# A change to a kernel

A Trainium2 kernel in Tile. Each change is traced through the code before it is run; then its result is given, and at the end why.

## The inputs

From the reference program:

~~~python
D_MODEL = 1024
BATCH = 1
SEQ = 1024
DEPTH = 2
GRID_W = 64
CTX_LEN = 256
HEAD_DIM = 64
GLA_HEADS = 4
NA_HEADS = 6
SWA_HEADS = 6
SWA_KV_HEADS = 2
GLA_W = GLA_HEADS * HEAD_DIM
NA_W = NA_HEADS * HEAD_DIM
SWA_W = SWA_HEADS * HEAD_DIM
SWA_KV_W = SWA_KV_HEADS * HEAD_DIM
MIX_WIDTH = GLA_W + NA_W + SWA_W
GLA_RANK = 16
GLA_TAU = 16.0
GLA_CHUNK = 64
NA_KH = 8
NA_KW = 16
NA_QW = 16
NA_CB = NA_KW + NA_QW
SWA_WINDOW = 128
SWA_BLOCK = 128
ROPE_THETA = 10000.0
NORM_EPS = 1e-6
D_FF = -(-8 * D_MODEL // (3 * 256)) * 256
IN_SPLITS = (GLA_W, GLA_W, GLA_W, GLA_W, GLA_RANK, GLA_RANK, NA_W, NA_W, NA_W, SWA_W, SWA_KV_W, SWA_KV_W)
IN_WIDTH = sum(IN_SPLITS)
kernel_name = 'hybrid_parallel_head_groups_dit'
_drawn_inputs = setup_inputs
def setup_inputs(seed: int = 0) -> dict:
    key = jax.random.key(seed)
    ks = jax.random.split(key, 24)
    f32 = jnp.float32
    D = D_MODEL
    def nrm(k, shape, s):
        return jax.random.normal(k, shape, f32) * s
    return {
        'x': nrm(ks[0], (BATCH, SEQ, D), 1.0),
        'c': nrm(ks[1], (BATCH, D), 1.0),
        'ctx': nrm(ks[2], (BATCH, CTX_LEN, D), 1.0),
        'c_ctx': nrm(ks[3], (D,), 1.0),
        'w_mod': nrm(ks[4], (DEPTH, D, 6 * D), 0.5 * D ** -0.5),
        'b_mod': nrm(ks[5], (DEPTH, 6 * D), 0.02),
        'norm_mix': 1.0 + nrm(ks[6], (DEPTH, D), 0.05),
        'norm_ffn': 1.0 + nrm(ks[7], (DEPTH, D), 0.05),
        'w_in': nrm(ks[8], (DEPTH, D, IN_WIDTH), D ** -0.5),
        'gla_wa2_f': nrm(ks[9], (DEPTH, GLA_RANK, GLA_W), GLA_RANK ** -0.5),
        'gla_ba_f': nrm(ks[10], (DEPTH, GLA_W), 0.5),
        'gla_wa2_b': nrm(ks[11], (DEPTH, GLA_RANK, GLA_W), GLA_RANK ** -0.5),
        'gla_ba_b': nrm(ks[12], (DEPTH, GLA_W), 0.5),
        'gla_norm': 1.0 + nrm(ks[13], (DEPTH, GLA_W), 0.05),
        'na_rpb': nrm(ks[14], (DEPTH, NA_HEADS, 2 * NA_KH - 1, 2 * NA_KW - 1), 0.1),
        'swa_sink': nrm(ks[15], (DEPTH, SWA_HEADS), 0.5),
        'w_out': nrm(ks[16], (DEPTH, MIX_WIDTH, D), MIX_WIDTH ** -0.5),
        'w_gate': nrm(ks[17], (DEPTH, D, D_FF), D ** -0.5),
        'w_up': nrm(ks[18], (DEPTH, D, D_FF), D ** -0.5),
        'w_down': nrm(ks[19], (DEPTH, D_FF, D), D_FF ** -0.5),
        'final_norm': 1.0 + nrm(ks[20], (D,), 0.05),
    }
def setup_inputs(seed=0):
    import zlib
    import numpy as np
    out = dict(_drawn_inputs(seed))
    spreads = {}
    factors = {'norm_mix': 3.772,
     'gla_wa2_f': 3.36,
     'gla_wa2_b': 3.295,
     'gla_norm': 7.884,
     'na_rpb': 8.0,
     'swa_sink': 8.0,
     'norm_ffn': 6.167}
    for name, (base, spread) in spreads.items():
        noise = np.random.default_rng([zlib.crc32(name.encode()), seed]).standard_normal(out[name].shape)
        drawn = base * np.exp(spread * noise) if base else spread * noise
        out[name] = jnp.asarray(drawn.astype(out[name].dtype))
    for name, factor in factors.items():
        out[name] = (out[name] * factor).astype(out[name].dtype)
    return out
~~~

## The kernel

This version passes the check below. Parts that the changes do not touch are left out, as marked.

~~~python
import math
from contextlib import ExitStack
import numpy as np
import concourse.bass as bass
import concourse.tile as tile
from concourse import mybir
from concourse.masks import make_identity
from concourse._compat import with_exitstack
F32 = mybir.dt.float32
F32R = mybir.dt.float32r
I32 = mybir.dt.int32
AF = mybir.ActivationFunctionType
ALU = mybir.AluOpType
AX = mybir.AxisListType
PSUM = bass.MemoryType.PSUM
DRAM = bass.MemoryType.DRAM
D = 1024
KD = 8
T = 1024
C = 256
N = T + C
DEPTH = 2
FF = 2816
NF = FF // 128
EPS = 1e-6
BIG = 1e30
B0, B1, BC = (0, 512), (512, 512), (1024, 256)
KR = (4, 16)
RP_H, RP_W = 23, 63
def host_constants():
# ... lines 31 to 52 left out
    s64, c64 = np.arange(64)[:, None], np.arange(64)[None, :]
    tri = np.zeros((2, 128, 128), f)
    for d in range(2):
        m = (s64 <= c64) if d == 0 else (s64 >= c64)
        for b in range(2):
            tri[d, 64 * b:64 * b + 64, 64 * b:64 * b + 64] = m
    bones = np.zeros((128, 2), f)
    bones[:64, 0] = 1.0 / 64
    bones[64:, 1] = 1.0 / 64
    sel = np.zeros((128, 4), f)
    for j in range(4):
        sel[32 * j, j] = 1.0
    zsel = np.zeros((112, 2), f)
    for b in (0, 56):
        zsel[b:b + 32, 0] = 1.0
# ... lines 68 to 70 left out
    return {
        "rope": np.ascontiguousarray(rope, f),
        "swam": swam,
        "nam": nam.reshape(2, 128, 1152),
        "tri": tri,
        "bones": bones,
        "zsel": zsel,
        "sel": sel,
    }
@with_exitstack
def hybrid_layers(ctx: ExitStack, tc: tile.TileContext, A, K, out):
    nc = tc.nc
    V, S, G, PE, SY = nc.vector, nc.scalar, nc.gpsimd, nc.tensor, nc.sync
    cst = ctx.enter_context(tc.tile_pool(name="cst", bufs=1))
    big = ctx.enter_context(tc.tile_pool(name="big", bufs=1))
    wp = ctx.enter_context(tc.tile_pool(name="wp", bufs=1))
    wk = ctx.enter_context(tc.tile_pool(name="wk", bufs=1))
    sm = ctx.enter_context(tc.tile_pool(name="sm", bufs=8))
    ps = ctx.enter_context(tc.tile_pool(name="ps", bufs=1, space=PSUM))
    dr = ctx.enter_context(tc.tile_pool(name="dr", bufs=1, space=DRAM))
    uid = [0]
    def nm(s):
        uid[0] += 1
        return f"{s}_{uid[0]}"
    def t_h(s, dt=F32R):
        return big.tile([128, N], dt, tag="h", name=nm(s), bufs=16)
    def t_s(s, dt=F32):
        return big.tile([128, N], dt, tag="s5", name=nm(s), bufs=9)
    def t_w2(s, shape=(128, 512), dt=F32):
        return wk.tile(list(shape), dt, tag="w2", name=nm(s), bufs=6)
    def t_ev(s):
        return wk.tile([128, 512], F32, tag="ev", name=nm(s), bufs=2)
    def t_p(s):
        return wk.tile([128, 640], F32, tag="p5", name=nm(s), bufs=4)
    def p_a(s):
        return ps.tile([128, 512], F32, tag="pa", name=nm(s), bufs=2)
    def p_b(s):
        return ps.tile([128, 512], F32, tag="pb", name=nm(s), bufs=3)
    def p_c(s):
        return ps.tile([128, 512], F32, tag="pc", name=nm(s), bufs=3)
    turn = [0]
    def either(f, g, s):
        turn[0] ^= 1
        return (f if turn[0] else g)(s)
    def small(s, w=1):
        return sm.tile([128, w], F32, tag=f"s{w}", name=nm(s), bufs=7)
    ident = cst.tile([128, 128], F32, name="ident")
    make_identity(nc, ident)
    ones = cst.tile([128, 128], F32, name="ones")
    G.memset(ones, 1.0)
    epsb = cst.tile([128, 1], F32, name="epsb")
    G.memset(epsb, EPS)
    rows = t_w2("rows", (128, 128))
    bmrows = t_w2("bmrows", (128, 128))
    G.memset(rows, 0.0)
# ... lines 126 to 134 left out
    pv = cst.tile([128, 64], F32, name="pv")
    bmT = cst.tile([128, 96], F32, name="bmT")
# ... lines 137 to 139 left out
    sT = cst.tile([128, KD, 32], F32, name="sT")
    G.memset(sT, 0.0)
    S.activation(sT[:, :, 0:2].rearrange("p k v -> p v k"), pp[:, 0:16].rearrange("p (v k) -> p v k", k=8), AF.Silu)
    V.tensor_copy(pv, pp[:, 0:64])
    V.tensor_copy(bmT, pp[:, 128:224])
    swam = cst.tile([128, 384], F32, name="swam")
    bones = cst.tile([128, 2], F32, name="bones")
    tri = cst.tile([128, 2, 128], F32, name="tri")
    zsel = cst.tile([112, 2], F32, name="zsel")
    sel = cst.tile([128, 4], F32, name="sel")
    SY.dma_start(sel, K["sel"])
    def load_constants():
        SY.dma_start(swam, K["swam"])
        SY.dma_start(bones, K["bones"])
        SY.dma_start(tri, K["tri"].rearrange("d p c -> p d c"))
        SY.dma_start(zsel, K["zsel"])
    modT = [cst.tile([128, 2, 48], F32, name=f"modT{l}") for l in range(DEPTH)]
    av = [cst.tile([128, 2, 2, 8], F32, name=f"av{l}") for l in range(DEPTH)]
    zs = [cst.tile([128, 112], F32, name=f"zs{i}") for i in range(2)]
# ... lines 159 to 162 left out
    fq = cst.tile([128, 40], F32, name="fq")
    wz = [None] * DEPTH
    nsink = [cst.tile([128, 6], F32, name=f"nsink{l}") for l in range(DEPTH)]
    qsc = cst.tile([128, 1], F32, name="qsc")
    G.memset(qsc[0:64], -0.125)
    G.memset(qsc[64:128], 1.0)
    xD = [dr.tile([128, KD, N], F32, name=f"xD{l}") for l in range(DEPTH)]
    yD = [[dr.tile([D, n], F32, name=f"yD{l}_{o}") for (o, n) in (B0, B1, BC)] for l in range(DEPTH)]
    vswD = [dr.tile([N, 128], F32, name=f"vswD{l}") for l in range(DEPTH)]
    vcD = [dr.tile([C, 384], F32, name=f"vcD{l}") for l in range(DEPTH)]
    vD = [dr.tile([T, 384], F32, name=f"vD{l}") for l in range(DEPTH)]
    naD = [[dr.tile([128, N], F32, name=f"naD{l}_{i}") for i in range(6)] for l in range(DEPTH)]
    swD = [[dr.tile([128, N], F32, name=f"swD{l}_{i}") for i in range(4)] for l in range(DEPTH)]
    sgD = [[dr.tile([128, N], F32, name=f"sgD{l}_{i}") for i in range(2)] for l in range(DEPTH)]
    laD = [[dr.tile([128, N], F32, name=f"laD{l}_{i}") for i in range(4)] for l in range(DEPTH)]
    rpD = [dr.tile([6, RP_H, RP_W], F32, name=f"rpD{l}") for l in range(DEPTH)]
    def t_raw(name, shape, dt=F32):
        return wp.tile(shape, dt, tag="wr", name=nm(name), bufs=2)
    def run(gen):
        for _ in gen:
            pass
    def merge(a, b, na, nb, drain=True):
        live = [True, True]
        while live[0] or (drain and live[1]):
            for i, (g, n) in enumerate(((a, na), (b, nb))):
                for _ in range(n):
                    if live[i]:
                        try:
                            r = next(g)
                        except StopIteration:
                            live[i] = False
                            break
                        yield r
    def seq(*gens):
        for g in gens:
            yield from g
    def split(raw, name, shape):
        h = wp.tile(shape, F32R, tag="wh", name=nm(name + "h"), bufs=4)
        S.activation(h, raw, AF.Copy)
        l = wp.tile(shape, F32R, tag="wl", name=nm(name + "l"), bufs=4)
        V.tensor_tensor(l, raw, h.bitcast(F32), ALU.subtract)
        return h, l
    def wcols(w, c0):
        r = t_raw("wr", [128, KD, 128])
        SY.dma_start(r, w[:, c0:c0 + 128].rearrange("(k p) f -> p k f", p=128))
        return split(r, "wc", [128, KD, 128])
    def wtok(w, pieces):
        width = sum(n for _, n in pieces)
        res = []
        for q in range(4):
            r = t_raw("wt", [128, 2, width])
            o = 0
            for c0, n in pieces:
                SY.dma_start(r[:, :, o:o + n],
                             w[256 * q:256 * q + 256, c0:c0 + n].rearrange("(k p) f -> p k f", p=128))
                o += n
            res.append(split(r, "wt", [128, 2, width]))
        return res
    def mod_vectors(l, w):
        for v in range(2):
            V.scalar_tensor_tensor(av[l][:, w, v], modT[l][:, v, 24 * w + 8:24 * w + 16], 1.0,
                                   pv[:, 16 + 16 * w + 8 * l:24 + 16 * w + 8 * l], ALU.add, ALU.mult)
    def modulation_first(l):
        acc = p_a("mod")
        for k in range(KD):
            ws = []
            for hf in range(2):
                r = t_h("wm", F32)
                (SY if hf else S).dma_start(r[:, 0:1024], A["w_mod"][l, k * 128:(k + 1) * 128,
                                                                     hf * 1024:hf * 1024 + 1024])
                ws.append(r)
            for j in range(4):
                PE.matmul(acc[32 * j:32 * j + 32, :], sT[:, k, :], ws[j // 2][:, (j % 2) * 512:(j % 2) * 512 + 512],
                          start=(k == 0), stop=(k == KD - 1), tile_position=(0, 32 * j))
        ev = t_w2("mev")
        V.tensor_copy(ev, acc)
        tp = p_a("modt")
        for i in range(4):
            PE.transpose(tp[:, i * 128:(i + 1) * 128], ev[:, i * 128:(i + 1) * 128], ident)
        for v in range(2):
            V.tensor_tensor(
                modT[l][:, v, 0:16].rearrange("p (j i) -> p j i", i=4),
                tp.rearrange("p (i j r) -> p j i r", i=4, r=32)[:, :, :, v],
                bmT[:, 48 * l:48 * l + 16].rearrange("p (j i) -> p j i", i=4),
                ALU.add)
        mod_vectors(l, 0)
    def modulation(l, u0, u1, alloc, bank):
        for u in range(u0, u1):
            mac = wk.tile([128, 128], F32, tag="mac", name=nm("mac"), bufs=1)
            for q in range(4):
                r = alloc()
                rv = r.rearrange("p (k f) -> p k f", k=2)
                SY.dma_start(rv, A["w_mod"][l, 256 * q:256 * q + 256, 512 * u:512 * u + 512]
                             .rearrange("(k p) f -> p k f", p=128))
                acc = bank("mod")
                for k in range(2):
                    for j in range(4):
                        PE.matmul(acc[32 * j:32 * j + 32, 0:128], sT[:, 2 * q + k, :], rv[:, k, 128 * j:128 * j + 128],
                                  start=(k == 0), stop=(k == 1), tile_position=(0, 32 * j))
                if q == 0:
                    V.tensor_copy(mac, acc[:, 0:128])
                else:
                    V.tensor_tensor(mac, mac, acc[:, 0:128], ALU.add)
                yield
            tp = bank("modt")
            PE.transpose(tp[:, 0:128], mac, ident)
            for v in range(2):
                V.tensor_tensor(modT[l][:, v, 4 * u:4 * u + 4],
                                tp[:, 0:128].rearrange("p (j r) -> p j r", r=32)[:, :, v],
                                bmT[:, 48 * l + 4 * u:48 * l + 4 * u + 4], ALU.add)
            if u == 3 or u == 9:
                mod_vectors(l, u // 6)
            yield
    def sumsq(x, o, n):
        ss = t_w2("ss")
        S.activation(ss[:, :n], x[0][:, o:o + n], AF.Square)
        for k in range(1, KD):
            sq = t_w2("sq")
            S.activation(sq[:, :n], x[k][:, o:o + n], AF.Square)
            V.tensor_tensor(ss[:, :n], ss[:, :n], sq[:, :n], ALU.add)
        return ss
    def rstd_block(x, o, n):
        ss = sumsq(x, o, n)
        m = n // 4
        pb = p_b("ssb")
        for j in range(n // 128):
            PE.matmul(pb[32 * j:32 * j + 32, 0:128], ones[:, 0:32], ss[:, 128 * j:128 * j + 128], start=True, stop=True,
                      tile_position=(0, 32 * j))
        rq = t_w2("rq", (128, 128))
        S.activation(rq[:m], pb[:m, 0:128], AF.Sqrt, bias=epsb[:m], scale=1.0 / D)
        V.reciprocal(rq[:m], rq[:m])
        pr = p_b("rsb")
        nt = n // 128
        rs = t_w2("rs")
        V.tensor_tensor(rs[:m, :n].rearrange("p (j t) -> p j t", t=128),
                        rq[:m].unsqueeze(1).to_broadcast([m, nt, 128]),
                        sel[:m, :nt].unsqueeze(2).to_broadcast([m, nt, 128]), ALU.mult)
        PE.matmul(pr[:, :n], ones[:m, :], rs[:m, :n], start=True, stop=True)
        rs = t_w2("rs")
        S.activation(rs[:, :n], pr[:, :n], AF.Copy)
        return rs
    def norm_block(l, which, x, hh, hl, blk):
        o, n = blk
        v = 1 if o == 1024 else 0
        rs = rstd_block(x, o, n)
        for k in range(KD):
            t = t_w2("nt")
            (G if k % 2 else V).tensor_tensor(t[:, :n], x[k][:, o:o + n], rs[:, :n], ALU.mult)
            a = av[l][:, which, v, k:k + 1]
            b = modT[l][:, v, 24 * which + k:24 * which + k + 1]
            V.tensor_scalar(t[:, :n], t[:, :n], a, b, ALU.mult, ALU.add)
            S.activation(hh[k][:, o:o + n], t[:, :n], AF.Copy)
            V.tensor_tensor(hl[k][:, o:o + n], t[:, :n], hh[k][:, o:o + n].bitcast(F32), ALU.subtract)
            yield
    def proj_T(w, hh, hl, blk, pt):
        o, n = blk
        wh, wl = w
        for k in range(KD):
            for i, (a, b) in enumerate(((wh, hh), (wh, hl), (wl, hh))):
                PE.matmul(pt[:, :n], a[:, k, :], b[k][:, o:o + n],
                          start=(k == 0 and i == 0), stop=(k == KD - 1 and i == 2))
    def proj_tok(ws, hh, hl, t, pt, c0, n):
        for k in range(KD):
            wh, wl = ws[k // 2]
            for i, (a, b) in enumerate(((hh, wh), (hh, wl), (hl, wh))):
                PE.matmul(pt[:, :n], a[k][:, t * 128:(t + 1) * 128], b[:, k % 2, c0:c0 + n],
                          start=(k == 0 and i == 0), stop=(k == KD - 1 and i == 2))
    blkidx = {0: 0, 512: 1, 1024: 2}
    def rev(t, off, dims):
        return bass.AP(tensor=t.tensor, offset=t.offset + off, ap=[list(t.ap[0])] + dims)
    def prep(l):
        raw = t_raw("wzr", [112, 4, 128])
        G.memset(raw, 0.0)
        for d, (w2, b2) in enumerate((("gla_wa2_f", "gla_ba_f"), ("gla_wa2_b", "gla_ba_b"))):
            b = 56 * d
            rv = raw.rearrange("r (p d) c -> r d p c", d=2)
            for r in range(3):
                SY.dma_start(rv[b + 16 * r:b + 16 * r + 16, d], A[w2][l].rearrange("r (p c) -> r p c", c=128))
            for r in range(2):
                SY.dma_start(rv[b + 48 + r:b + 49 + r, d],
                             A[b2][l].rearrange("(o p c) -> o p c", o=1, c=128))
        rf = raw.rearrange("r a b -> r (a b)")
        wz[l] = cst.tile([112, 4, 128], F32R, tag="wz", name=nm("wz"))
        hi = t_w2("wzh", (112, 512), F32R)
        V.tensor_copy(hi, rf)
        lo = t_w2("wzl", (112, 512))
        V.tensor_tensor(lo, rf, hi.bitcast(F32), ALU.subtract)
        V.tensor_scalar(lo, lo, zsel[:, 1:2], None, ALU.mult)
        V.scalar_tensor_tensor(wz[l].rearrange("r a b -> r (a b)"), hi.bitcast(F32), zsel[:, 0:1], lo,
                               ALU.mult, ALU.add)
        SY.dma_start(nsink[l], A["swa_sink"][l:l + 1, :].broadcast_to([128, 6]))
        V.tensor_scalar(nsink[l], nsink[l], -1.0, None, ALU.mult)
        z = t_w2("rz", (6, RP_H * 21))
        G.memset(z, 0.0)
        zv = rpD[l].rearrange("h a b -> h (a b)").rearrange("h (t f) -> h t f", t=3)
        for i in range(3):
            SY.dma_start(zv[:, i], z)
        rb = t_w2("rb", (6, 465))
        SY.dma_start(rb, A["na_rpb"][l].rearrange("h a b -> h (a b)"))
        rv = t_w2("rv", (6, 465))
        V.tensor_scalar(rv, rev(rb, 464, [[-1, 465]]), -1.0, None, ALU.mult)
        SY.dma_start(rpD[l][:, 4:19, 16:47], rv.rearrange("h (a b) -> h a b", b=31))
    def gla(l, hh, hl, ctx_out):
# ... lines 366 to 368 left out
        blks = (BC, B0, B1)
        def vtile(t):
            return vt[t // 5][:, (t % 5) * 256:(t % 5) * 256 + 256]
        def gproj(items, put, with_ctx=True):
            w = [wcols(w_in, c0) for c0, _ in items]
            for blk in blks:
                for i, (c0, ctx_too) in enumerate(items):
                    if blk is BC and not (ctx_too or with_ctx):
                        continue
                    pt = either(p_a, p_c, "gp")
                    proj_T(w[i], hh, hl, blk, pt)
                    put(i, blk, pt)
                    yield
        kT, qT = [t_s("gk"), t_s("gk")], [t_s("gq"), t_s("gq")]
        dsts = [kT[0], qT[0], kT[1], qT[1]]
        def put_qk(i, blk, pt):
            o, n = blk
            S.activation(dsts[i][:, o:o + n], pt[:, :n], AF.Copy)
        def put_g(i, blk, pt):
            o, n = blk
            ev = t_ev("gg")
            S.activation(ev[:, :n], pt[:, :n], AF.Silu)
            SY.dma_start(sgD[l][i][:, o:o + n], ev[:, :n])
# ... lines 392 to 429 left out
        def chain():
            state = [[None, None], [None, None]]
            for d, blk, visit in ((0, BC, 0), (1, BC, 1), (0, B0, 0), (1, B1, 0), (0, B1, 1), (1, B0, 1)):
                for p in range(2):
                    state[p][d] = yield from gla_block(l, p, d, blk, visit, qT[p], kT[p], oT[p], vtile,
                                                       state[p][d], ctx_out or blk is not BC)
        def finish():
            fb = blks if ctx_out else blks[1:]
            pb = p_b("gms")
            for p in range(2):
                for o, n in fb:
                    sq = t_w2("osq")
                    S.activation(sq[:, :n], oT[p][:, o:o + n], AF.Square)
                    for j in range(n // 128):
                        c = 2 * (10 * p + o // 128 + j)
                        PE.matmul(pb[:, c:c + 2], sq[:, 128 * j:128 * j + 128], bones, start=True, stop=True)
            if not ctx_out:
                V.memset(pb[:, 16:20], 1.0)
            S.activation(fq[:, 0:36 + 4 * ctx_out], pb[:, 0:36 + 4 * ctx_out], AF.Sqrt, bias=epsb)
            V.reciprocal(fq[:, 0:36 + 4 * ctx_out], fq[:, 0:36 + 4 * ctx_out])
            for p in range(2):
                gn = pv[:, 56 + 2 * l + p:57 + 2 * l + p]
                for o, n in fb:
                    nt, c = n // 128, 2 * (10 * p + o // 128)
                    sg = t_w2("sg")
                    SY.dma_start(sg[:, :n], sgD[l][p][:, o:o + n])
                    bc = t_w2("bc")
                    V.tensor_copy(bc[:, :n].rearrange("p (j c) -> p j c", c=64),
                                  fq[:, c:c + 2 * nt].unsqueeze(2).to_broadcast([128, 2 * nt, 64]))
                    tp = p_c("fqt")
# ... lines 460 to 467 left out
    def gla_block(l, p, d, blk, visit, qT, kT, oT, vtile, st_in, full):
        o, n = blk
        nt, nch = n // 128, n // 64
# ... lines 471 to 493 left out
        tp = p_b("ket")
# ... lines 495 to 499 left out
        def csv(c):
            return cs[c % 2][:, (c // 2) * 64:(c // 2) * 64 + 64]
# ... lines 502 to 510 left out
        sx = wk.tile([128, 7, 64], F32, tag="sx", name=nm("sx"), bufs=2)
        st_out = wk.tile([128, 64], F32, tag="gst", name=nm("gst"), bufs=6)
# ... lines 513 to 562 left out
    def swa_proj(l, hh, hl, ctx_out):
        w_in = A["w_in"][l]
        for g in range(2):
            ws = wtok(w_in, ((2208 + 192 * g, 192), (2592 + 64 * g, 64), (2720 + 64 * g, 64)))
            for o, n in (BC, B0, B1):
                sts = []
                for j in range(n // 128):
# ... lines 570 to 579 left out
                    if o < 1024:
                        m4 = tm[:, 0:256].rearrange("p (h a c) -> p h a c", a=2, c=32)
                        rt = wk.tile([128, 96], F32, tag="rt", name=nm("rt"), bufs=2)
# ... lines 583 to 596 left out
                for i in range(2):
# ... lines 598 to 605 left out
                    SY.dma_start(swD[l][2 * g + i][:, o:o + n], ev[:, :n])
    def nv_proj(l, hh, hl):
        w_in = A["w_in"][l]
        ws = wtok(w_in, ((1824, 384),))
        for t in range(10):
            pt = p_a("nvp")
            proj_tok(ws, hh, hl, t, pt, 0, 384)
            ev = t_ev("nvev")
            S.activation(ev[:, :384], pt[:, :384], AF.Copy)
            dst = vD[l][t * 128:(t + 1) * 128, :] if t < 8 else vcD[l][(t - 8) * 128:(t - 7) * 128, :]
            SY.dma_start(dst, ev[:, :384])
            yield
    def nqk_proj(l, hh, hl, ctx_out):
        w_in = A["w_in"][l]
        for p in range(3):
            for qk in range(2):
                w = wcols(w_in, 1056 + 384 * qk + 128 * p)
                for blk in (BC, B0, B1):
# ... lines 624 to 635 left out
                    yield
    def load_dup(src, r0, nn):
        r = t_s("raw")
        for i in range(2):
            SY.dma_start(r[64 * i:64 * i + 64, 0:nn], src[r0:r0 + 64, 0:nn])
        return r
    def make_q(src, r0, nn, alloc):
        r = load_dup(src, r0, nn)
        q = alloc("q", F32R)
        S.activation(q[:, 0:nn], r[:, 0:nn], AF.Copy)
        G.tensor_tensor(q[64:128, 0:nn], r[64:128, 0:nn], q[64:128, 0:nn].bitcast(F32), ALU.subtract)
        return q
    def make_k(src, r0, alloc):
        r = load_dup(src, r0, N)
        k1, k2 = alloc("k1", F32R), alloc("k2", F32R)
        S.activation(k1, r, AF.Copy)
        G.tensor_tensor(k2[0:64], r[0:64], k1[0:64].bitcast(F32), ALU.subtract)
        return k1, k2
    def qk(dst, q, k, qs, ks):
        PE.matmul(dst, qs(q), ks(k[0]), start=True, stop=False)
        PE.matmul(dst, qs(q)[0:64], ks(k[1])[0:64], start=False, stop=True)
    def softmax_pair(nl, emit_loc, emit_ctx, bias, nsk, rr):
        m = small("m", 2)
        sc = p_c("sc")
        pr = [t_p("P") if nsk is not None else wp.tile([128, 640], F32, tag=w, name=nm("P"), bufs=4)
# ... lines 661 to 672 left out
        for i in range(2):
            P = pr[i][:, 0:nl + 256]
# ... lines 675 to 682 left out
    flip = [0]
    def evac(dst, src):
        flip[0] ^= 1
        if flip[0]:
            V.tensor_copy(dst, src)
        else:
            S.activation(dst, src, AF.Copy)
    def pv_pair(pr, nck, vfun, op, bank):
        c = 0
        while c < nck:
# ... lines 693 to 708 left out
            c += w
    def normalised(op, rr, nt, grid=False):
        bc = t_w2("bc")
        n = 128 * nt
# ... lines 713 to 718 left out
        dst, num, den = ys[:, :n], op[:, :n], rt[:, :n]
# ... lines 720 to 725 left out
    def pipeline(tiles):
        before = None
        for scores, values in tiles:
            scores()
            if before:
                before()
            before = values
            yield
        before()
    def swa_mix(l, ctx_out):
        nn = N if ctx_out else T
        vsw = t_s("vsw")
        SY.dma_start(vsw.rearrange("p (t e) -> p t e", e=128), vswD[l].rearrange("(t p) e -> p t e", p=128))
        ks = [make_k(swD[l][2 * g + 1], 64, t_s) for g in range(2)]
        def tile(pair, qs, nsk, b, i, jt, nt, box):
            lo, hi = (max(i - 1, 0), min(i + 2, 8)) if i < 8 else (0, 0)
            m0 = 128 * (lo - i + 1) if i < 8 else 0
            cks = list(range(lo, hi)) + [8, 9]
            nl = 128 * (hi - lo)
            def qsl(x):
                return x[:, i * 128:(i + 1) * 128]
            def scores():
                if jt == 0:
                    box["rr"] = small("rr", 8)
                box[jt] = softmax_pair(
                    nl,
                    lambda a, dst: qk(dst, qs[a], ks[pair[a][0]], qsl, lambda x: x[:, lo * 128:hi * 128]),
                    lambda a, dst: qk(dst, qs[a], ks[pair[a][0]], qsl, lambda x: x[:, T:N]),
                    lambda a: swam[:, m0:m0 + nl], nsk, box["rr"][:, 2 * jt:2 * jt + 2])
            def vf(a, c):
                o = cks[c] * 128 + 64 * pair[a][0]
                return vsw[:, o:o + 64]
            def values():
                if jt == 0:
                    box["op"] = p_b("swo")
                op = box["op"]
                pv_pair(box[jt], len(cks), vf, op[:, 128 * jt:128 * jt + 128], p_b)
                if jt == nt - 1:
                    ys = normalised(op, box["rr"], nt)
                    for a in range(2):
                        r0 = 640 + 64 * (3 * pair[a][0] + pair[a][1])
                        SY.dma_start(yD[l][b][r0:r0 + 64, :], ys[64 * a:64 * a + 64, :128 * nt])
            return scores, values
        def tiles():
            for pair in (((0, 0), (0, 1)), ((1, 0), (1, 1)), ((0, 2), (1, 2))):
                qs = [make_q(swD[l][2 * g + j // 2], 64 * (j % 2), nn, t_s) for g, j in pair]
                h0, h1 = [3 * g + j for g, j in pair]
                nsk = rev(nsink[l], h0, [[h1 - h0, 2]])
                for b, grp in enumerate(((0, 1, 2, 3), (4, 5, 6, 7), (8, 9))[:3 if ctx_out else 2]):
                    box = {}
                    for jt, i in enumerate(grp):
                        yield tile(pair, qs, nsk, b, i, jt, len(grp), box)
        return pipeline(tiles())
    CS = (0, 8, 24, 32)
    PAT = (0, 1, 1, 2)
    PCOL = (16, 8, 0)
    def na_mix(l, ctx_out):
        nn = N if ctx_out else T
        vctx = t_s("vctx")
        SY.dma_start(vctx[:, 0:768].rearrange("p (t e) -> p t e", e=384), vcD[l].rearrange("(t p) e -> p t e", p=128))
        def tile(p, qs, ks, half, n, nt, gms, vw, box):
            ctx_tile = half == 2
            def qsl(x):
                o = T + 128 * n if ctx_tile else (4 * half + n) * 128
                return x[:, o:o + 128]
            def ksl(x):
                return x[:, 0:T].rearrange("p (r c) -> p r c", c=64)[:, 4 * half:4 * half + 12, CS[n]:CS[n] + 32]
            def scores():
                if n == 0:
                    box["rr"] = small("rr", 8)
                box[n] = softmax_pair(
                    0 if ctx_tile else 384,
                    lambda j, dst: qk(dst, qs[j], ks[j], qsl, ksl),
                    lambda j, dst: qk(dst, qs[j], ks[j], qsl, lambda x: x[:, T:N]),
                    lambda j: gms[j][:, PAT[n] * 384:(PAT[n] + 1) * 384],
                    None, box["rr"][:, 2 * n:2 * n + 2])
            def vf(a, c):
                if c < 3 and not ctx_tile:
                    o = ((n % 2) * 4 + half + c) * 128 + 64 * a
                    return vw[n // 2][:, o:o + 64]
                o = (c if ctx_tile else c - 3) * 384 + 128 * p + 64 * a
                return vctx[:, o:o + 64]
            def values():
                if n == 0:
                    box["op"] = p_b("nao")
                op = box["op"]
                pv_pair(box[n], 2 if ctx_tile else 5, vf, op[:, n * 128:(n + 1) * 128],
                        p_a)
                if n == nt - 1:
                    ys = normalised(op, box["rr"], nt, not ctx_tile)
                    SY.dma_start(yD[l][half][256 + 128 * p:384 + 128 * p, :], ys[:, :128 * nt])
            return scores, values
        def tiles():
            for p in range(3):
# ... lines 820 to 841 left out
                for half in range(2):
# ... lines 843 to 853 left out
                    for n in range(4):
                        yield tile(p, qs, ks, half, n, 4, gms, vw, box)
        return pipeline(tiles())
    def out_proj(l, blks):
        yh, yl = [t_h("yh") for _ in range(KD)], [t_h("yl") for _ in range(KD)]
        x = [t_s("x") for _ in range(KD)]
        nn = N if len(blks) == 3 else T
        for k in range(KD):
            SY.dma_start(x[k][:, :nn], xD[l][:, k, :nn])
        def part(grp):
            for o, n in grp:
                for k in range(KD):
                    r = t_w2("yr")
                    SY.dma_start(r[:, :n], yD[l][blkidx[o]][128 * k:128 * k + 128, :])
                    S.activation(yh[k][:, o:o + n], r[:, :n], AF.Copy)
                    V.tensor_tensor(yl[k][:, o:o + n], r[:, :n], yh[k][:, o:o + n].bitcast(F32), ALU.subtract)
            for m in range(KD):
                w = wcols(A["w_out"][l], 128 * m)
                for o, n in grp:
                    pt = either(p_a, p_c, "op")
                    proj_T(w, yh, yl, (o, n), pt)
                    v = 1 if o == 1024 else 0
                    V.scalar_tensor_tensor(x[m][:, o:o + n], pt[:, :n], modT[l][:, v, 16 + m:17 + m],
                                           x[m][:, o:o + n], ALU.mult, ALU.add)
                yield
        run(part(blks[:-1]))
        def norms():
            for blk in blks[:-1]:
                yield from norm_block(l, 1, x, yh, yl, blk)
        run(merge(part(blks[-1:]), norms(), 1, 2))
        run(norm_block(l, 1, x, yh, yl, blks[-1]))
        return x, yh, yl
    def ffn(l, x, hh, hl, blks):
        for f in range(NF):
            wg = wcols(A["w_gate"][l], 128 * f)
            wu = wcols(A["w_up"][l], 128 * f)
            r = t_raw("wd", [128, D])
            SY.dma_start(r, A["w_down"][l, 128 * f:128 * f + 128, :])
            wd = split(r, "wd", [128, D])
            for o, n in blks:
                pg = p_a("pg")
                proj_T(wg, hh, hl, (o, n), pg)
                pu = p_a("pu")
                proj_T(wu, hh, hl, (o, n), pu)
                a = t_w2("a")
                S.activation(a[:, :n], pg[:, :n], AF.Silu)
                V.tensor_tensor(a[:, :n], a[:, :n], pu[:, :n], ALU.mult)
                ah, al = t_w2("ah", dt=F32R), t_w2("al", dt=F32R)
                S.activation(ah[:, :n], a[:, :n], AF.Copy)
                V.tensor_tensor(al[:, :n], a[:, :n], ah[:, :n].bitcast(F32), ALU.subtract)
                v = 1 if o == 1024 else 0
                for m in range(KD):
                    pd = either(p_b, p_c, "pd")
                    for i, (w, b) in enumerate(((wd[0], ah), (wd[0], al), (wd[1], ah))):
                        PE.matmul(pd[:, :n], w[:, m * 128:(m + 1) * 128], b[:, :n], start=(i == 0), stop=(i == 2))
                    V.scalar_tensor_tensor(x[m][:, o:o + n], pd[:, :n], modT[l][:, v, 40 + m:41 + m],
                                           x[m][:, o:o + n], ALU.mult, ALU.add)
                yield (f, (o, n))
    x = [t_s("x") for _ in range(KD)]
    for o, n in (BC, B0, B1):
        raws = []
        for j in range(n // 128):
            r = wp.tile([128, D], F32, tag="wh" if j % 2 == 0 else "wl", name=nm("xr"), bufs=4)
            t0 = o + j * 128
            src = A["x"][0, t0:t0 + 128, :] if o < T else A["ctx"][0, t0 - T:t0 - T + 128, :]
            (S if j % 2 else SY).dma_start(r, src)
            raws.append(r)
        for k in range(KD):
            tp = either(p_b, p_c, "xt")
            for j in range(n // 128):
                PE.transpose(tp[:, j * 128:(j + 1) * 128], raws[j][:, k * 128:(k + 1) * 128], ident)
            evac(x[k][:, o:o + n], tp[:, :n])
    modulation_first(0)
    load_constants()
    for l in range(DEPTH):
        ctx_out = l < DEPTH - 1
        blks = (BC, B0, B1) if ctx_out else (B0, B1)
        if l == 0:
            hh, hl = [t_h("hh") for _ in range(KD)], [t_h("hl") for _ in range(KD)]
            for blk in (BC, B0, B1):
                run(norm_block(l, 0, x, hh, hl, blk))
        nn = N if ctx_out else T
        for k in range(KD):
            SY.dma_start(xD[l][:, k, :nn], x[k][:, :nn])
        prep(l)
        chain, finish = gla(l, hh, hl, ctx_out)
        rest = modulation(l, 4, 12, lambda: t_raw("wm", [128, 1024]), p_a) if l == 0 else iter(())
        proj = seq(swa_proj(l, hh, hl, ctx_out), nv_proj(l, hh, hl), nqk_proj(l, hh, hl, ctx_out))
        proj = merge(proj, rest, 2, 1)
        run(merge(chain(), proj, 1, 1, False))
        run(merge(seq(finish(), swa_mix(l, ctx_out)), proj, 1, 1))
        run(na_mix(l, ctx_out))
        x, hh, hl = out_proj(l, blks)
        ahead = modulation(l + 1, 0, 12, lambda: t_s("wm")[:, 0:1024], p_c) if ctx_out else iter(())
        for step in merge(ffn(l, x, hh, hl, blks), ahead, 1, 1):
            if ctx_out and step is not None and step[0] == NF - 1:
                run(norm_block(l + 1, 0, x, hh, hl, step[1]))
    for o, n in (B0, B1):
        ss = sumsq(x, o, n)
        outs = [wp.tile([128, D], F32, tag="wh", name=nm("fo"), bufs=4) for _ in range(4)]
        for k in range(KD):
            t = t_w2("fx")
            S.activation(t, x[k][:, o:o + n], AF.Copy, scale=pv[:, 48 + k:49 + k])
            tp = either(p_b, p_c, "ft")
            for j in range(4):
                PE.transpose(tp[:, j * 128:(j + 1) * 128], t[:, j * 128:(j + 1) * 128], ident)
            for j in range(4):
                evac(outs[j][:, k * 128:(k + 1) * 128], tp[:, j * 128:(j + 1) * 128])
        pb = p_a("fss")
        for j in range(4):
            PE.matmul(pb[:, j:j + 1], ss[:, 128 * j:128 * j + 128], ones[:, 0:1], start=True, stop=True)
        fr = small("fr", 8)
        S.activation(fr[:, 0:4], pb[:, 0:4], AF.Sqrt, bias=epsb, scale=1.0 / D)
        V.reciprocal(fr[:, 0:4], fr[:, 0:4])
        for j in range(4):
            V.tensor_scalar(outs[j], outs[j], fr[:, j:j + 1], None, ALU.mult)
            SY.dma_start(out[0, o + 128 * j:o + 128 * j + 128, :], outs[j])
_INS = ['x', 'c', 'ctx', 'c_ctx', 'w_mod', 'b_mod', 'norm_mix', 'norm_ffn', 'w_in', 'gla_wa2_f', 'gla_ba_f',
        'gla_wa2_b', 'gla_ba_b', 'gla_norm', 'na_rpb', 'swa_sink', 'w_out', 'w_gate', 'w_up', 'w_down', 'final_norm']
_OUTS = [((1, 1024, 1024), 'float32')]
def kernel(**inputs):
# ... lines 975 to 981 left out
    for name in _INS:
        a = _np.ascontiguousarray(inputs[name])
        arrays[f"in_{name}_dram"] = a
        ins[name] = nc.dram_tensor(f"in_{name}_dram", a.shape, _mybir.dt.from_np(a.dtype), kind="ExternalInput").ap()
    for name, a in host_constants().items():
        arrays[f"in_const_{name}_dram"] = a
        consts[name] = nc.dram_tensor(f"in_const_{name}_dram", a.shape, _mybir.dt.from_np(a.dtype),
                                      kind="ExternalInput").ap()
    outs = []
    for i, (shape, dtype) in enumerate(_OUTS):
        dt = _mybir.dt.from_np(_np.dtype(dtype))
        outs.append(nc.dram_tensor(f"out_{i}_dram", shape, dt, kind="ExternalOutput").ap())
# ... lines 994 to 999 left out
~~~

## The check

Each version is built for the chip and then run in the instruction-level simulator with its race detector on. The run must end, and the outputs must be finite and agree with the reference within bounds. A version can fail by a data race, a semaphore race, a deadlock, NaN or inf, wrong values, a read of memory that it has not written, or a refusal by the build. The simulator fills memory that was never written with NaN and refuses most reads of bytes that still belong to an earlier tile. Tile gives a tile its slot at its first write; tiles of one tag take their slots in the order in which the code first writes them, while other ready work may be reordered; a deadlock over slots is found when the kernel is built. The race detector takes semaphore waits and drains, with what follows from them, as order. Queue order serves between TensorE's matmuls and transposes, except in the row-tile case below; on another engine it does not order a compute instruction's write after an earlier compute instruction's read, whatever the distance. It also counts as data races, when nothing orders them, two engines on one PSUM bank and 32-partition quadrant, reads included; two matmuls from different row tiles of one tiling mode into one bank and quadrant; and two Pool instructions in which different Q7 cores both read or both write the same 16 partitions, the cores being counted from each operand's start partition. A wait on an engine's compute instruction covers its earlier compute instructions. Most reads of SBUF or PSUM bytes last written under another tensor's name are refused, padding included.

## Change 1, to the kernel above

~~~diff
--- before.py
+++ after.py
@@ -59,9 +59,6 @@
     bones = np.zeros((128, 2), f)
     bones[:64, 0] = 1.0 / 64
     bones[64:, 1] = 1.0 / 64
-    sel = np.zeros((128, 4), f)
-    for j in range(4):
-        sel[32 * j, j] = 1.0
     zsel = np.zeros((112, 2), f)
     for b in (0, 56):
         zsel[b:b + 32, 0] = 1.0
@@ -75,7 +72,6 @@
         "tri": tri,
         "bones": bones,
         "zsel": zsel,
-        "sel": sel,
     }
 @with_exitstack
 def hybrid_layers(ctx: ExitStack, tc: tile.TileContext, A, K, out):
@@ -118,8 +114,8 @@
     make_identity(nc, ident)
     ones = cst.tile([128, 128], F32, name="ones")
     G.memset(ones, 1.0)
-    epsb = cst.tile([128, 1], F32, name="epsb")
-    G.memset(epsb, EPS)
+    mhalf = cst.tile([128, 40], F32, name="mhalf")
+    G.memset(mhalf, -0.5)
     rows = t_w2("rows", (128, 128))
     bmrows = t_w2("bmrows", (128, 128))
     G.memset(rows, 0.0)
@@ -146,8 +142,6 @@
     bones = cst.tile([128, 2], F32, name="bones")
     tri = cst.tile([128, 2, 128], F32, name="tri")
     zsel = cst.tile([112, 2], F32, name="zsel")
-    sel = cst.tile([128, 4], F32, name="sel")
-    SY.dma_start(sel, K["sel"])
     def load_constants():
         SY.dma_start(swam, K["swam"])
         SY.dma_start(bones, K["bones"])
@@ -273,46 +267,54 @@
             if u == 3 or u == 9:
                 mod_vectors(l, u // 6)
             yield
-    def sumsq(x, o, n):
-        ss = t_w2("ss")
-        S.activation(ss[:, :n], x[0][:, o:o + n], AF.Square)
-        for k in range(1, KD):
+    def square_sums(x, blks):
+        ss = {o: t_p("ss") for o, _ in blks}
+        def add(k, blk):
+            o, n = blk
+            if k == 0:
+                S.activation(ss[o][:, :n], x[0][:, o:o + n], AF.Square)
+                return
             sq = t_w2("sq")
             S.activation(sq[:, :n], x[k][:, o:o + n], AF.Square)
-            V.tensor_tensor(ss[:, :n], ss[:, :n], sq[:, :n], ALU.add)
-        return ss
-    def rstd_block(x, o, n):
-        ss = sumsq(x, o, n)
-        m = n // 4
+            V.tensor_tensor(ss[o][:, :n], ss[o][:, :n], sq[:, :n], ALU.add)
+        return ss, add
+    def inverse_root(dst, src, scale, n):
+        V.tensor_scalar(dst, src, scale, EPS, ALU.mult, ALU.add)
+        G.tensor_tensor(dst, dst, mhalf[:, :n], ALU.pow)
+    def token_rstd(ss, n):
         pb = p_b("ssb")
         for j in range(n // 128):
-            PE.matmul(pb[32 * j:32 * j + 32, 0:128], ones[:, 0:32], ss[:, 128 * j:128 * j + 128], start=True, stop=True,
-                      tile_position=(0, 32 * j))
-        rq = t_w2("rq", (128, 128))
-        S.activation(rq[:m], pb[:m, 0:128], AF.Sqrt, bias=epsb[:m], scale=1.0 / D)
-        V.reciprocal(rq[:m], rq[:m])
+            PE.matmul(pb[:, j:j + 1], ss[:, 128 * j:128 * j + 128], ones[:, 0:1], start=True, stop=True)
+        rq = small("rq", 8)
+        inverse_root(rq[:, :n // 128], pb[:, :n // 128], 1.0 / D, n // 128)
+        return rq
+    def across(rq, n):
+        bc = t_w2("rbc")
+        V.tensor_copy(bc[:, :n].rearrange("p (j t) -> p j t", t=128),
+                      rq[:, :n // 128].unsqueeze(2).to_broadcast([128, n // 128, 128]))
         pr = p_b("rsb")
-        nt = n // 128
-        rs = t_w2("rs")
-        V.tensor_tensor(rs[:m, :n].rearrange("p (j t) -> p j t", t=128),
-                        rq[:m].unsqueeze(1).to_broadcast([m, nt, 128]),
-                        sel[:m, :nt].unsqueeze(2).to_broadcast([m, nt, 128]), ALU.mult)
-        PE.matmul(pr[:, :n], ones[:m, :], rs[:m, :n], start=True, stop=True)
+        for j in range(n // 128):
+            PE.transpose(pr[:, 128 * j:128 * j + 128], bc[:, 128 * j:128 * j + 128], ident)
         rs = t_w2("rs")
         S.activation(rs[:, :n], pr[:, :n], AF.Copy)
         return rs
-    def norm_block(l, which, x, hh, hl, blk):
+    def modulate(l, which, t, k, hh, hl, blk):
         o, n = blk
         v = 1 if o == 1024 else 0
-        rs = rstd_block(x, o, n)
+        a = av[l][:, which, v, k:k + 1]
+        b = modT[l][:, v, 24 * which + k:24 * which + k + 1]
+        S.activation(hh[k][:, o:o + n], t, AF.Identity, bias=b, scale=a)
+        u = t_w2("u")
+        V.tensor_scalar(u[:, :n], t, a, b, ALU.mult, ALU.add)
+        V.tensor_tensor(hl[k][:, o:o + n], u[:, :n], hh[k][:, o:o + n].bitcast(F32), ALU.subtract)
+    def norm_block(l, which, x, ss, hh, hl, blk):
+        o, n = blk
+        with tc.high_priority(0):
+            rs = across(token_rstd(ss[o], n), n)
         for k in range(KD):
             t = t_w2("nt")
             (G if k % 2 else V).tensor_tensor(t[:, :n], x[k][:, o:o + n], rs[:, :n], ALU.mult)
-            a = av[l][:, which, v, k:k + 1]
-            b = modT[l][:, v, 24 * which + k:24 * which + k + 1]
-            V.tensor_scalar(t[:, :n], t[:, :n], a, b, ALU.mult, ALU.add)
-            S.activation(hh[k][:, o:o + n], t[:, :n], AF.Copy)
-            V.tensor_tensor(hl[k][:, o:o + n], t[:, :n], hh[k][:, o:o + n].bitcast(F32), ALU.subtract)
+            modulate(l, which, t[:, :n], k, hh, hl, blk)
             yield
     def proj_T(w, hh, hl, blk, pt):
         o, n = blk
@@ -443,10 +445,9 @@
                     for j in range(n // 128):
                         c = 2 * (10 * p + o // 128 + j)
                         PE.matmul(pb[:, c:c + 2], sq[:, 128 * j:128 * j + 128], bones, start=True, stop=True)
-            if not ctx_out:
-                V.memset(pb[:, 16:20], 1.0)
-            S.activation(fq[:, 0:36 + 4 * ctx_out], pb[:, 0:36 + 4 * ctx_out], AF.Sqrt, bias=epsb)
-            V.reciprocal(fq[:, 0:36 + 4 * ctx_out], fq[:, 0:36 + 4 * ctx_out])
+            for p in range(2):
+                c0, c1 = 20 * p, 20 * p + (20 if ctx_out else 16)
+                inverse_root(fq[:, c0:c1], pb[:, c0:c1], 1.0, c1 - c0)
             for p in range(2):
                 gn = pv[:, 56 + 2 * l + p:57 + 2 * l + p]
                 for o, n in fb:
@@ -860,6 +861,7 @@
         nn = N if len(blks) == 3 else T
         for k in range(KD):
             SY.dma_start(x[k][:, :nn], xD[l][:, k, :nn])
+        ss, add = square_sums(x, blks)
         def part(grp):
             for o, n in grp:
                 for k in range(KD):
@@ -875,15 +877,17 @@
                     v = 1 if o == 1024 else 0
                     V.scalar_tensor_tensor(x[m][:, o:o + n], pt[:, :n], modT[l][:, v, 16 + m:17 + m],
                                            x[m][:, o:o + n], ALU.mult, ALU.add)
+                    add(m, (o, n))
                 yield
         run(part(blks[:-1]))
         def norms():
             for blk in blks[:-1]:
-                yield from norm_block(l, 1, x, yh, yl, blk)
+                yield from norm_block(l, 1, x, ss, yh, yl, blk)
         run(merge(part(blks[-1:]), norms(), 1, 2))
-        run(norm_block(l, 1, x, yh, yl, blks[-1]))
+        run(norm_block(l, 1, x, ss, yh, yl, blks[-1]))
         return x, yh, yl
     def ffn(l, x, hh, hl, blks):
+        ss, add = square_sums(x, blks)
         for f in range(NF):
             wg = wcols(A["w_gate"][l], 128 * f)
             wu = wcols(A["w_up"][l], 128 * f)
@@ -908,21 +912,51 @@
                         PE.matmul(pd[:, :n], w[:, m * 128:(m + 1) * 128], b[:, :n], start=(i == 0), stop=(i == 2))
                     V.scalar_tensor_tensor(x[m][:, o:o + n], pd[:, :n], modT[l][:, v, 40 + m:41 + m],
                                            x[m][:, o:o + n], ALU.mult, ALU.add)
-                yield (f, (o, n))
+                    if f == NF - 1:
+                        add(m, (o, n))
+                yield (f, (o, n), ss)
+    def final_block(x, ss, blk):
+        o, n = blk
+        fr = token_rstd(ss[o], n)
+        outs = [wp.tile([128, D], F32, tag="wh", name=nm("fo"), bufs=4) for _ in range(4)]
+        for k in range(KD):
+            t = t_w2("fx")
+            S.activation(t, x[k][:, o:o + n], AF.Copy, scale=pv[:, 48 + k:49 + k])
+            tp = either(p_b, p_c, "ft")
+            for j in range(4):
+                PE.transpose(tp[:, j * 128:(j + 1) * 128], t[:, j * 128:(j + 1) * 128], ident)
+            for j in range(4):
+                if j % 2:
+                    S.activation(outs[j][:, k * 128:(k + 1) * 128], tp[:, j * 128:(j + 1) * 128], AF.Copy,
+                                 scale=fr[:, j:j + 1])
+                else:
+                    V.tensor_scalar(outs[j][:, k * 128:(k + 1) * 128], tp[:, j * 128:(j + 1) * 128], fr[:, j:j + 1],
+                                    None, ALU.mult)
+        for j in range(4):
+            SY.dma_start(out[0, o + 128 * j:o + 128 * j + 128, :], outs[j])
     x = [t_s("x") for _ in range(KD)]
     for o, n in (BC, B0, B1):
         raws = []
-        for j in range(n // 128):
+        nt = n // 128
+        sq = small("xsq", 8)
+        for j in range(nt):
             r = wp.tile([128, D], F32, tag="wh" if j % 2 == 0 else "wl", name=nm("xr"), bufs=4)
             t0 = o + j * 128
             src = A["x"][0, t0:t0 + 128, :] if o < T else A["ctx"][0, t0 - T:t0 - T + 128, :]
             (S if j % 2 else SY).dma_start(r, src)
+            junk = t_raw("junk", [128, D])
+            S.activation(junk, r, AF.Square, accum_out=sq[:, j:j + 1])
             raws.append(r)
+        inverse_root(sq[:, :nt], sq[:, :nt], 1.0 / D, nt)
+        rs = across(sq, n)
         for k in range(KD):
-            tp = either(p_b, p_c, "xt")
-            for j in range(n // 128):
+            tp = either(p_a, p_c, "xt")
+            for j in range(nt):
                 PE.transpose(tp[:, j * 128:(j + 1) * 128], raws[j][:, k * 128:(k + 1) * 128], ident)
-            evac(x[k][:, o:o + n], tp[:, :n])
+            e = t_p("xe")
+            S.activation(e[:, :n], tp[:, :n], AF.Copy)
+            V.tensor_tensor(x[k][:, o:o + n], e[:, :n], rs[:, :n], ALU.mult)
+            SY.dma_start(xD[0][:, k, o:o + n], e[:, :n])
     modulation_first(0)
     load_constants()
     for l in range(DEPTH):
@@ -931,10 +965,12 @@
         if l == 0:
             hh, hl = [t_h("hh") for _ in range(KD)], [t_h("hl") for _ in range(KD)]
             for blk in (BC, B0, B1):
-                run(norm_block(l, 0, x, hh, hl, blk))
-        nn = N if ctx_out else T
-        for k in range(KD):
-            SY.dma_start(xD[l][:, k, :nn], x[k][:, :nn])
+                o, n = blk
+                for k in range(KD):
+                    modulate(0, 0, x[k][:, o:o + n], k, hh, hl, blk)
+        else:
+            for k in range(KD):
+                SY.dma_start(xD[l][:, k, :T], x[k][:, :T])
         prep(l)
         chain, finish = gla(l, hh, hl, ctx_out)
         rest = modulation(l, 4, 12, lambda: t_raw("wm", [128, 1024]), p_a) if l == 0 else iter(())
@@ -946,28 +982,11 @@
         x, hh, hl = out_proj(l, blks)
         ahead = modulation(l + 1, 0, 12, lambda: t_s("wm")[:, 0:1024], p_c) if ctx_out else iter(())
         for step in merge(ffn(l, x, hh, hl, blks), ahead, 1, 1):
-            if ctx_out and step is not None and step[0] == NF - 1:
-                run(norm_block(l + 1, 0, x, hh, hl, step[1]))
-    for o, n in (B0, B1):
-        ss = sumsq(x, o, n)
-        outs = [wp.tile([128, D], F32, tag="wh", name=nm("fo"), bufs=4) for _ in range(4)]
-        for k in range(KD):
-            t = t_w2("fx")
-            S.activation(t, x[k][:, o:o + n], AF.Copy, scale=pv[:, 48 + k:49 + k])
-            tp = either(p_b, p_c, "ft")
-            for j in range(4):
-                PE.transpose(tp[:, j * 128:(j + 1) * 128], t[:, j * 128:(j + 1) * 128], ident)
-            for j in range(4):
-                evac(outs[j][:, k * 128:(k + 1) * 128], tp[:, j * 128:(j + 1) * 128])
-        pb = p_a("fss")
-        for j in range(4):
-            PE.matmul(pb[:, j:j + 1], ss[:, 128 * j:128 * j + 128], ones[:, 0:1], start=True, stop=True)
-        fr = small("fr", 8)
-        S.activation(fr[:, 0:4], pb[:, 0:4], AF.Sqrt, bias=epsb, scale=1.0 / D)
-        V.reciprocal(fr[:, 0:4], fr[:, 0:4])
-        for j in range(4):
-            V.tensor_scalar(outs[j], outs[j], fr[:, j:j + 1], None, ALU.mult)
-            SY.dma_start(out[0, o + 128 * j:o + 128 * j + 128, :], outs[j])
+            if step is not None and step[0] == NF - 1:
+                if ctx_out:
+                    run(norm_block(l + 1, 0, x, step[2], hh, hl, step[1]))
+                else:
+                    final_block(x, step[2], step[1])
 _INS = ['x', 'c', 'ctx', 'c_ctx', 'w_mod', 'b_mod', 'norm_mix', 'norm_ffn', 'w_in', 'gla_wa2_f', 'gla_ba_f',
         'gla_wa2_b', 'gla_ba_b', 'gla_norm', 'na_rpb', 'swa_sink', 'w_out', 'w_gate', 'w_up', 'w_down', 'final_norm']
 _OUTS = [((1, 1024, 1024), 'float32')]
~~~

### Trace

1. Hunks in order.
- Host: `sel` removed.
- `epsb` replaced by `mhalf` [128,40] = -0.5.
- The `sel` tile and its DMA removed.
- `square_sums`: `ss` in tag "p5" (4 slots), `sq` in "w2".
- `inverse_root`: V `tensor_scalar`, then G `pow` in place.
- `token_rstd`, `across`: one-column matmuls and transposes in "pb", `rq` in "s8".
- `modulate`: S Identity with pointer scale and bias, `u` in "w2"; `tc.high_priority(0)` in `norm_block`.
- `finish`: two `inverse_root` calls, memset removed.
- `out_proj`, `ffn`: `add` inlined.
- `final_block`: four `outs` in "wh", alternating S and V evacuation of `tp`.
- Input stage: `junk` in "wr", `accum_out`, `tp` in "pa"/"pc", `e` in "p5", stores to `xD[0]`.
- Main loop: direct `modulate`, `xD[1][:, k, :T]`, `final_block` called inside the `ffn` loop.

2. Removed names. Is `epsb` or `sel` still used? Printed uses were in `rstd_block`, `finish` and the tail, all replaced. Parts of `gla`, `finish` and `normalised` are left out.

3. Operand legality. In `inverse_root` only V reads `src`, which may be PSUM. G touches `dst` (`rq`, `fq`, `sq`) and `mhalf`, all SBUF from partition 0 over 128 partitions, so each Q7 core stays on its own 16 partitions. The widest call has n = 20, within the 40 columns of `mhalf`. On `ALU.pow` for GpSimd and on `tc.high_priority`, the Trainium skill does not say; both stay open as build risks.

4. `token_rstd` and `across`, n = 512. Matmul j gives `pb[t, j]` = sum over partitions of `ss[:, 128j+t]`, columns 0..3, each with `start=True, stop=True`. The Trainium skill, "PSUM — Partial Sum Buffer", states that a first matmul clears bits, not data, so earlier columns survive. V reads columns 0..3 only. `bc[p, j, t] = rq[p, j]`, and its transpose gives `pr[t, 128j+p] = rq[p, j]`, the rstd of token 128j+p on every partition. For n = 256, j = 0, 1, and the reads `[:, :2]` and `[:, :256]` match the writes.

5. `finish`. Column c = 2(10p + o/128 + j). With `ctx_out`, all of 0..39 are written. Without it p = 0 writes 0..15 and p = 1 writes 20..35; the reads are 0:16 and 20:36. The later `fq[:, c:c + 2 * nt]` reads are 0:8, 8:16, 20:28, 28:36. The dropped memset covered 16:20, which nothing reads now.

6. Input stage. `sq[:, j]` is the per-token sum of squares over 1024 features, written for j < nt before `sq[:, :nt]` is read. `x[k]` holds normalised input and `xD[0]` receives the raw `e` for BC, B0 and B1, all 1280 columns. `out_proj` reloads `x` from `xD[l]`, so the residual is raw. "wh" holds two `raws` per block, "wr" holds unread `junk`, and `rs` keeps one of six "w2" slots. `xD[1][:, k, :T]` matches `nn = T` in layer 1.

7. "p5" pressure. In `out_proj` layer 0, `ss[1024]` and `ss[0]` are first written at m = 0 of `part(blks[:-1])`, `ss[512]` in the last part: three of four slots. The attention users of "p5" come earlier. In `ffn` the three new `ss` are written at f = 21, after `token_rstd` has released the older ones. No cycle here.

8. In-place `hh` in layer 0. `norm_block(1, 0, ...)` for block BC overwrites `hh[k][:, 1024:1280]` after f = 21 has read it; the other blocks use other columns. `av[1]` comes from `ahead`: 12 × 5 = 60 yields merged one for one with 66 `ffn` yields, finished before step 64, the first with f = 21.

9. "wh" slots at f = 21 of layer 1. Each f writes three "wh" tiles through `split`: call them G (`wg[0]`), U (`wu[0]`), W (`wd[0]`). `wp.tile(shape, F32R, tag="wh", ..., bufs=4)` gives four slots. With `blks = (B0, B1)` the loop `for o, n in blks` reads G and U in `proj_T` and W in the `pd` matmuls once per block. The `yield (f, (o, n), ss)` stands inside that loop, so after B0 the main loop runs `final_block(x, step[2], step[1])` before the B1 code is traced. G, U and W still have their B1 readers ahead. Held: three. Free: one.

10. `final_block(B0)`. `outs` are four "wh" tiles. At k = 0, j = 0 V writes `outs[0]` and takes the last slot. At j = 1 S writes `outs[1][:, 0:128]` and needs a slot. `outs[0]` is released only by its DMA, after k = 7. Can the B1 work release G, U and W first? It is written later in the code, but ready work may be reordered, so the question is whether it depends on the stalled writes.

11. G and U. `pg = p_a("pg")` and `pu = p_a("pu")` use "pa", which `final_block` does not touch (`token_rstd` uses `p_b`, `tp` uses `p_b`/`p_c`). The B1 `proj_T` calls read only G, U, the "wl" parts, `hh`, `hl`. They can run, releasing G and U. `outs[1]` and `outs[2]` get those slots. All four slots are then W, `outs[0]`, `outs[1]`, `outs[2]`; `outs[3]` needs W.

12. W. Its last readers are the B1 `PE.matmul(pd[:, :n], w[:, m * 128:...], ...)` for m = 0..7, with `pd = either(p_b, p_c, "pd")`. These tiles share "pb" and "pc" with the eight `tp` of `final_block`, four per tag, which the code writes earlier. Tiles of one tag are first written in code order, so B1's `pd` tiles follow all four `tp` of their tag. Each tag has three slots. Every `tp` has a reader that writes `outs[3]` (j = 3), so none is released before `outs[3]` has a slot. `tp` for k = 0..5 fill three slots in each tag; k = 6 and k = 7 find none. No B1 `pd` can be written, and W is never released.

13. The cycle: `outs[3]` needs W's slot, W needs the B1 `pd` matmuls, `pd` needs `tp` at k = 6, 7, those need a released `tp`, and a release needs the write to `outs[3]`. Releasing `outs[0]` also needs `tp` at k = 7. "w2" ordering only tightens this: B1's `a`, `ah`, `al` follow the eight `fx` tiles. In the passing version the four `outs` were allocated after `ffn` had ended, with all of "wh" free.

14. Remaining places. S and V read different columns of one `tp` bank in `final_block`; Tile serialises two engines on one bank within a tile, so this is ordered. In `modulate`, `hl = u - hh` makes `hh + hl` equal `u` even where S's fused rounding differs from V's. SBUF growth is 160 bytes of `mhalf` against 20 bytes removed.

15. Weighing. The slot cycle of steps 12 and 13 holds on every schedule and follows from printed lines alone: `bufs=4` on "wh", `bufs=3` on "pb" and "pc", and the position of the `yield`. A deadlock over slots shows at build, ahead of any simulated fault. The open items of step 3 could refuse the kernel earlier, but no printed line shows that they do. The forecast is a deadlock found when the kernel is built, at the first write of `outs[3]` in `final_block` for B0.

Verdict before the run: it deadlocks (chance of passing: 4 in 100).

### Result

The version deadlocked.

~~~text
DeadlockException: Deadlock detected!
Tile ft_5404_29387 (needed by I-29388, InstMatmult from kernel.py::927) is waiting for a slot of tag 'pb' of pool 'ps' (bufs=3); all of that tag's slots are held by ft_5392_29321, ft_5396_29343, ft_5400_29365.
Tile ft_5406_29398 (needed by I-29399, InstMatmult from kernel.py::927) is waiting for a slot of tag 'pc' of pool 'ps' (bufs=3); all of that tag's slots are held by ft_5394_29332, ft_5398_29354, ft_5402_29376.
Tile fo_5390_29318 (needed by I-29329, InstActivation from kernel.py::930) is waiting for a slot of tag 'wh' of pool 'wp' (bufs=4); all of that tag's slots are held by fo_5387_29315, fo_5388_29316, fo_5389_29317, wdh_5363_29184.
If the tiles on a line above must be live at the same time, raise bufs= for their tag or give some of them another tag.
  line 1013, in kernel: with _tile.TileContext(nc, schedule_with_timeline_sim=True) as tc:
~~~

## Trying a fix

Steps 12 and 13 found this: `fo_5390` is `outs[3]`, barred from "wh" by `fo_5387`, `fo_5388`, `fo_5389` and `wdh_5363`; `ft_5404` and `ft_5406` are `tp` at k = 6 and 7. Four outputs need slots not waiting on B1, without moving the early `final_block` call.

~~~diff
--- before.py
+++ after.py
@@ -919,5 +919,6 @@
         o, n = blk
         fr = token_rstd(ss[o], n)
-        outs = [wp.tile([128, D], F32, tag="wh", name=nm("fo"), bufs=4) for _ in range(4)]
+        outs = [t_raw("fo", [128, D]) for _ in range(2)]
+        outs += [wp.tile([128, D], F32, tag=w, name=nm("fo"), bufs=4) for w in ("wh", "wl")]
         for k in range(KD):
             t = t_w2("fx")
~~~

At f = 21 `split` holds three of four slots in each of "wh" and "wl", and both "wr" slots free once the raws are split. B0's outputs take 1 + 1 + 2, so every `tp` drains before B1's `pd`. B1's outputs follow B0's stores. All three tags already hold 4096 bytes per partition, so space is unchanged. The remaining risk is a value or race fault in the new norm code that the build failure hid. Chance of passing: 86 in 100.

The patched version passed the check.

The run confirms that the slot cycle is gone and that no second fault stood behind it in the check; the patched version was not run on a chip. The patch cures the fault, keeps the early `final_block` call and gives up no part of the change. "Four outputs need slots not waiting on B1" asks too much: `fo_5388` and `fo_5389` had slots in the message, and only `outs[3]` needed the slot held until B1's `pd` matmuls. "B1's outputs follow B0's stores" holds for the two in "wr"; those in "wh" and "wl" can take slots that B1's weight tiles release.

## Why change 1 failed

The deciding rule is Tile's slot allocation: a tile takes its slot at its first write, one tag's tiles are first written in code order, and a slot frees after the last access. The new call of `final_block` at the `yield` inside `ffn`'s block loop sets the outputs of B0 beside weight tiles that B1 still reads. The kernel before the change wrote `outs` after `ffn` had ended, when no weight tile had a reader left in the code.

On a chip. The build stops while the instructions are being ordered, so no program exists and nothing reaches a chip.

The trace in hindsight. Steps 12 and 13 decided it, on the count of step 9. Step 6 is false in one count that did not affect the verdict: "wh" holds two `raws` for B0 and B1, but only one for BC, where `nt` is 2 and j = 1 goes to "wl". Step 3's doubts are settled for the build and simulator: the patched version keeps `ALU.pow` on G and `tc.high_priority`. Step 2 rested on left-out lines; that pass shows no leftover use of `epsb` or `sel`.

To carry over. When a block of code moves to a `yield` inside another loop, count for each pool tag the tiles that still have readers later in that loop plus the new tiles that must be live together, against `bufs`. Then check whether those later readers need slots of a tag that the stalled block has already filled.
